# A change to a kernel

A Trainium2 kernel in raw Bass. Each change is traced through the code before it is run; then its result is given, and at the end why.

## The inputs

From the reference program:

~~~python
D_MODEL = 1024
BATCH = 1
SEQ = 512
DEPTH = 1
CTX_LEN = 256
GRID_W = 64
CHUNK = 64
N_DIR = 2
GLA_HEADS = 4
GLA_DK = 64
GLA_DV = 128
GLA_RANK = 16
GLA_TAU = 16.0
GLA_QK = GLA_HEADS * GLA_DK
GLA_V = GLA_HEADS * GLA_DV
GDN_HEADS = 4
GDN_DK = 128
GDN_DV = 128
GDN_QK = GDN_HEADS * GDN_DK
GDN_V = GDN_HEADS * GDN_DV
CONV_K = 3
CONV_CH = 2 * GDN_QK + GDN_V
EPS = 1e-6
SPLIT_SIZES = (GLA_QK, GLA_QK, GLA_V, GLA_V, N_DIR * GLA_RANK,
               GDN_QK, GDN_QK, GDN_V, GDN_V, N_DIR * GDN_HEADS, N_DIR * GDN_HEADS,
               2 * D_MODEL)
D_IN = sum(SPLIT_SIZES)
DEPTH_2 = 2
HEAD_DIM = 64
NSA_HEADS = 4
NSA_KV_HEADS = 1
CMP_LEN = 32
CMP_STRIDE = 16
CMP_HIDDEN = 128
SEL_BLOCK = 64
SEL_TOP = 16
NSA_WINDOW = 512
MLA_HEADS = 4
MLA_Q_RANK = 256
MLA_KV_RANK = 128
MLA_NOPE = 64
MLA_ROPE = 32
MLA_V = 64
ROPE_THETA = 10000.0
SWA_HEADS = 8
SWA_KV_HEADS = 1
SWA_WINDOW = 128
REL_BUCKETS = 32
REL_MAX_DIST = 512
N_BIAS_HEADS = NSA_HEADS + SWA_HEADS
NEG = -1e30
def setup_inputs(seed=0):
    out = dict(first_inputs(seed))
    for name, value in second_inputs(seed + 1).items():
        if name != "x":
            out[name + "_2"] = value
    return out
def setup_inputs(seed=0):
    import zlib
    import numpy as np
    out = dict(_drawn_inputs(seed))
    spreads = {}
    factors = {'c_ctx': 2.693,
     'gla_ub': 5.999,
     'gla_onorm': 4.464,
     'gdn_onorm': 4.427,
     'b_gate': 4.251,
     'mla_q_norm_2': 3.016,
     'swa_sinks_2': 6.147}
    for name, (base, spread) in spreads.items():
        noise = np.random.default_rng([zlib.crc32(name.encode()), seed]).standard_normal(out[name].shape)
        drawn = base * np.exp(spread * noise) if base else spread * noise
        out[name] = __import__('jax').numpy.asarray(drawn.astype(out[name].dtype))
    for name, factor in factors.items():
        out[name] = (out[name] * factor).astype(out[name].dtype)
    return out
~~~

## The kernel

This version passes the check below. Parts that the changes do not touch are left out, as marked.

~~~python
import itertools
import numpy as np
import concourse.bass as bass
from concourse import mybir
F32 = mybir.dt.float32
ACT = mybir.ActivationFunctionType
ALU = mybir.AluOpType
AX = mybir.AxisListType
EPS = 1e-6
NEG = -1e30
AQ, AK, AV, AG, ALR, BQ, BK, BV, BG, BB, MG = 0, 256, 512, 1024, 1536, 1568, 2080, 2592, 3104, 3616, 3632
N_Q, N_KV, N_G, M_CQ, M_CKV, M_KR, S_Q, S_KV, ZC = 0, 256, 640, 652, 908, 1036, 1068, 1580, 1708
C_ID, C_SEL, C_TRI, C_ONES, C_BLK, C_LVL, C_NST, C_INC, C_EYE, C_ROPE, C_OK, C_REV, C_HEAD, C_FOLD, C_BB = 0, 128, 130, 386, 514, 642, 1410, 1538, 1666, 1730, 1858, 1859, 1987, 1991, 2023
C_N = 2039
class Count:
    def __init__(self):
        self.n, self.at, self.final = 0, {}, False
# ... lines 18 to 26 left out
        self.at[name] = self.n
# ... lines 28 to 30 left out
class Lane:
    def __init__(self, eng, sem=None, count=None):
        self.go, self.sem, self.count, self.seen = eng, sem, count, {}
    def wait_ge(self, sem, value):
        if value > self.seen.get(sem, 0):
            self.seen[sem] = value
            self.go.wait_ge(sem, value)
# ... lines 38 to 42 left out
class Banks:
    def __init__(self, whole):
        self.whole, self.banks = whole, [whole[:, 512 * i:512 * i + 512] for i in range(8)]
        self.k, self.ring, self.of, self.before, self.emptied = 0, list(range(8)), {}, {}, {}
    def begin(self):
        self.k, self.ring, self.now = 0, list(range(8)), {}
    def take(self, t, *name, bank=None):
        b = bank
        if b is None:
            b = self.ring[self.k % len(self.ring)]
            self.k += 1
        self.wait_empty(t, b, name)
        self.of[name] = b
        return self.banks[b]
    def wait_empty(self, t, b, name):
        if b in self.now:
            for sem, value in self.emptied.get(self.now[b], ()):
                t.wait_ge(sem, value)
        self.now[b] = name
    def take_two(self, t, *name, bank):
        for b in (bank, bank + 1):
            self.wait_empty(t, b, name)
        self.of[name] = bank
        return self.two(*name)
    def two(self, *name):
        b = self.of.get(name, 0)
        return self.whole[:, 512 * b:512 * b + 1024]
    def __getitem__(self, name):
        return self.banks[self.of.get(name, 0)]
    def empty(self, sem, count, *name):
        self.emptied[name] = self.emptied.get(name, ()) + ((sem, count.n),)
def program(nc, I, out):
    nc_allow = nc.allow_non_contiguous_dma(reason="small strided loads")
    nc_allow.__enter__()
    sv, sa, sg, st = (nc.alloc_semaphore(f"{e}_finished") for e in ("vector", "scalar", "gpsimd", "tensor"))
    nv, na, ng, nt = Count(), Count(), Count(), Count()
# ... lines 79 to 97 left out
    ps = Banks(nc.alloc_psum_tensor("PS", [128, 4096], F32))
    def mm(t, o, l, r, s, p):
        return t.matmul(o, l, r, start=s, stop=p, skip_group_check=True)
    RS, SLOT = 3, 4096
    ring = sb(RS * SLOT)
# ... lines 103 to 158 left out
    cst = sb(C_N)
    ident = cst[:, C_ID:C_ID + 128]
    sel = cst[:, C_SEL:C_SEL + 2]
    tri = [cst[:, C_TRI + 128 * n:C_TRI + 128 * n + 128] for n in range(2)]
# ... lines 163 to 218 left out
    def setup_s(s):
        s.go.dma_start(cinv[:, :, 0], I["c"][0].rearrange("(p t) -> p t", t=8)).then_inc(s_c, 16)
        s.go.dma_start(cinv[:, :, 1], I["c_ctx"].rearrange("(p t) -> p t", t=8)).then_inc(s_c, 16)
        s.go.dma_start(cst[:, 0:C_TRI], I["consts"][:, 0:C_TRI]).then_inc(s_cst, 16)
# ... lines 223 to 227 left out
        for half, ks in ((0, (0, 2)), (1, (1, 3))):
# ... lines 229 to 232 left out
            sl = slice(4 * half, 4 * half + 4)
            s.go.dma_start(aq[:, sl, :], wl[1][0][0][:, sl, :]).then_inc(s_ring[ring_slot(1)] if half else s_aq, 16)
        s.go.dma_start(cst[:, C_TRI:], I["consts"][:, C_TRI:]).then_inc(s_cst2, 16)
# ... lines 236 to 240 left out
    def setup_t(t):
# ... lines 242 to 251 left out
        for i, (k, lo, hi) in enumerate(BIAS):
            p = ps.take(t, "brow", k, lo, bank=i)
            mm(t.go, p[0:13, 0:hi - lo], rt[0:33, 0:13], oh[0:33, 640 * k + lo:640 * k + hi], True, True).then_inc(st, nt("brow", k, lo))
        ps.ring = [4, 5, 6, 7]
        def mod(k):
            t.wait_ge(s_wm[k], 16)
            p = ps.take(t, "mod", k, bank=k // 2 if k % 2 else None)
# ... lines 259 to 262 left out
        def mod_turned(k):
            t.wait_ge(sv, nv["mrow", k])
            p = ps.take(t, "modT", k, bank=2 + k // 2 if k % 2 else None)
# ... lines 266 to 276 left out
        ps.ring = list(range(8))
# ... lines 278 to 296 left out
    def low_rank(t, half):
        w, = weights(t, 0)
        for lo, hi in XC:
            hx, h = (hT, "hT") if lo else (hC, "hC")
            b = 4 if lo else 5
            p = ps.banks[b] if half else ps.take(t, "alr", lo, bank=b)
# ... lines 303 to 311 left out
    def queries(t, a, t0, t1):
        w, = weights(t, 1) if t0 >= 4 else wviews(1)
        t.wait_ge(s_aq, 16)
        p = ps.banks[6 + a] if t0 else ps.take(t, "aq", a, bank=6 + a)
# ... lines 316 to 323 left out
    def rsq_g(g, o, *name):
        g.wait_ge(sv, nv[("rsq",) + name])
        g.do.tensor_tensor(o, o, mhalf_c[0:o.shape[0], :].to_broadcast([o.shape[0], o.shape[1]]), ALU.pow).then_inc(sg, ng("rsq", *name))
    def setup_v(v):
# ... lines 328 to 341 left out
        v.do.scalar_tensor_tensor(out=bg, in0=vc("bmod", 8, 8), scalar=1.0, in1=vc("norm_g", 0, 8), op0=ALU.add, op1=ALU.mult).then_inc(sv, nv())
# ... lines 343 to 346 left out
        def turned(k):
            c = slice(4 * (k % 2), 4 * (k % 2) + 4)
            A_, B_ = (x.rearrange("p (j m) -> p j m", j=2)[:, :, c] for x in (modA, modB))
            bm, g_, bg_ = (x.unsqueeze(1).to_broadcast([128, 2, 4]) for x in (vc("bmod", 4 * (k % 2), 4), vc("norm_g", 4 * (k % 2), 4), bg[:, c]))
# ... lines 351 to 390 left out
    def setup_a(a):
# ... lines 392 to 399 left out
        a.do.activation(csv[:, :, 0:2], cinv, ACT.Silu, bias=0.0, scale=1.0).then_inc(sa, na("silu_c"))
# ... lines 401 to 403 left out
        for k, lo, hi in BIAS:
            a.wait_ge(st, nt["brow", k, lo])
            a.do.activation(brow[0:13, 640 * k + lo:640 * k + hi], ps["brow", k, lo][0:13, 0:hi - lo], ACT.Copy, bias=0.0, scale=1.0).then_inc(sa, na("brow"))
            ps.empty(sa, na, "brow", k, lo)
        for m in range(1, 8, 2):
            a.wait_ge(st, nt["hT", m])
            a.do.activation(hT[:, m, :], ps["hT", m][:, :], ACT.Copy, bias=0.0, scale=1.0).then_inc(sa, na())
            ps.empty(sa, na, "hT", m)
        for m in range(1, 8, 2):
            a.wait_ge(st, nt["hC", m])
            a.do.activation(hC[:, m, :], ps["hC", m][:, 0:256], ACT.Copy, bias=0.0, scale=1.0).then_inc(sa, na())
# ... lines 415 to 452 left out
    M = Space(gap_lo, hT_end, gap_hi)
    yaT = M(2048).rearrange("p (h n) -> p h n", h=4)
    beta = M(48).rearrange("p (a k) -> p a k", a=6)
    glog = M(48).rearrange("p (a k) -> p a k", a=6)
    mark2 = (M.a, M.b)
    aqT = M(1024).rearrange("p (a n) -> p a n", a=2)
    akT = M(1536).rearrange("p (a n) -> p a n", a=2)
    alrT = M(768)
    av = M(3072).rearrange("p (a n) -> p a n", a=6)
    oA = M(2048).rearrange("p (a n) -> p a n", a=4)
    up = M(512)
    rm = M(1536).rearrange("p (a n) -> p a n", a=2)
    tabs = M(16)
    u = M(48).rearrange("p (a k) -> p a k", a=6)
    u2 = M(48).rearrange("p (a k) -> p a k", a=6)
    gmark = (M.a, M.b)
    U = M(3072).rearrange("p (q n) -> p q n", q=4)
    E = M(3072).rearrange("p (q n) -> p q n", q=4)
    Bch = U.rearrange("p q (c s) -> p q c s", s=64)
# ... lines 472 to 479 stand in the diff
    SP_ = rmf[:, 0:512].rearrange("p (a k n) -> p a k n", a=2, k=2)
    AT = rmf[:, 512:1536].rearrange("p (b a h n) -> p b a h n", b=2, a=2, h=2)
    gate = [up, alrT[:, 0:512], M(512), M(512)]
    last = [63, 0]
    s_up, s_tabs = landing("gla_up"), landing("gdn_tabs")
    XC = ((256, 768), (0, 256))
    UQ = [(q, lo, hi) for q in range(4) for lo, hi in ((0, 512), (512, 768))]
    def step_of(n, step):
        return step if n == 0 else (3 - step if step < 4 else 15 - step)
    def gla_s(s):
# ... lines 490 to 494 left out
        s.go.dma_start(tabs[:, 0:8], I["gdn_a_log"][0:1].rearrange("a n h -> a (n h)").to_broadcast([128, 8])).then_inc(s_tabs, 16)
        s.go.dma_start(tabs[:, 8:16], I["gdn_dt_bias"][0:1].rearrange("a n h -> a (n h)").to_broadcast([128, 8])).then_inc(s_tabs, 16)
        for k in range(3, 7):
            load(s, k)
    def gla_t(t):
        low_rank(t, 1)
        queries(t, 0, 4, 8)
        ps.ring = list(range(7))
# ... lines 503 to 521 left out
        ps.ring = list(range(8))
        nt.mark("weights", 1)
        w, = weights(t, 2)
        for a in range(6):
            p = ps.take(t, "av", a)
            projN(t, p, w, 0, 512, a, ("av", a))
            if a == 2:
# ... lines 529 to 603 stand in the diff
        meet(v, "setup")
        def keys_of(a):
            for lo, hi in XC:
                v.wait_ge(st, nt["ak", a, lo])
                v.do.tensor_copy(akT[:, a, lo:hi], ps["ak", a, lo][:, 0:hi - lo]).then_inc(sv, nv())
                ps.empty(sv, nv, "ak", a, lo)
        def value(a):
            v.wait_ge(st, nt["av", a])
            v.do.tensor_copy(av[:, a, :], ps["av", a][:, :]).then_inc(sv, nv("av", a))
            ps.empty(sv, nv, "av", a)
# ... lines 614 to 624 left out
        pv = ps["bb",][:, 0:96].rearrange("p (a k) -> p a k", a=6)
        v.do.tensor_tensor(u, pv[:, :, 8:16], tabs[:, 8:16].unsqueeze(1).to_broadcast([128, 6, 8]), ALU.add).then_inc(sv, nv("dt"))
        ps.empty(sv, nv, "bb")
        v.do.tensor_scalar(beta, beta, 0.5, 0.5, ALU.mult, ALU.add).then_inc(sv, nv())
        keys_of(0)
        gla_sums_v(v, 0)
        gla_sums_v(v, 1)
        keys_of(1)
        gla_queries_v(v, 0)
        value(0)
# ... lines 635 to 647 stand in the diff
        qs = slice(2 * hp, 2 * hp + 2)
        v.wait_ge(sa, na["softplus"])
        v.do.scalar_tensor_tensor(out=U[:, qs, :], in0=U[:, qs, :], scalar=0.0, in1=E[:, qs, :], op0=ALU.min, op1=ALU.subtract).then_inc(sv, nv())
        x0, x1 = U[:, 2 * hp, :], U[:, 2 * hp + 1, ::-1]
        v.wait_ge(sg, ng["rm"])
        v.do.tensor_tensor_scan(x0, rm[:, 0, :], x0, 0.0, ALU.mult, ALU.add).then_inc(sv, nv())
        v.do.tensor_tensor_scan(x1, rm[:, 1, ::-1], x1, 0.0, ALU.mult, ALU.add).then_inc(sv, nv("b", hp))
        r0, r1 = Rf[:, 2 * hp, :, :], Rf[:, 2 * hp + 1, :, :]
        if hp == 0:
            v.do.scalar_tensor_tensor(out=u, in0=u, scalar=0.0, in1=u2, op0=ALU.max, op1=ALU.add).then_inc(sv, nv())
            v.do.scalar_tensor_tensor(out=glog, in0=u, scalar=-1.0, in1=tabs[:, 0:8].unsqueeze(1).to_broadcast([128, 6, 8]),
                                      op0=ALU.mult, op1=ALU.mult).then_inc(sv, nv())
        v.do.memset(Rf[:, qs, :, :], 0.0).then_inc(sv, nv())
        v.do.tensor_copy(r0[:, :, 1:4], Bch[:, 2 * hp, :, 15:63:16]).then_inc(sv, nv())
        v.do.tensor_copy(r1[:, :, 0:3], Bch[:, 2 * hp + 1, :, 16:64:16]).then_inc(sv, nv("r", hp))
    def gla_queries_v(v, hp):
        for n in range(2):
# ... lines 665 to 685 stand in the diff
    def gla_keys_v(v, hp):
        def times(n, j):
            reg, s0, s1 = key_region(hp, n, j)
            v.wait_ge(sa, na["key", hp, n, j])
# ... lines 690 to 696 stand in the diff
                reg, s0, s1 = key_region(hp, n, j)
                v.do.tensor_tensor(reg, Rf[:, q, 4:12, j:j + 1].to_broadcast([128, 8, s1 - s0]), Bch[:, q, 4:12, s0:s1],
                                   ALU.subtract).then_inc(sv, nv("key", hp, n, j))
                if j:
                    times(n, j - 1)
            times(n, 3)
    def gla_ends_v(v, hp):
        for n in range(2):
            q = 2 * hp + n
            kd = E[:, n, :]
            v.do.tensor_tensor(kd.rearrange("p (c s) -> p c s", s=64), Bch[:, q, :, last[n]:last[n] + 1].to_broadcast([128, 12, 64]),
# ... lines 708 to 714 stand in the diff
        v.wait_ge(sa, na["dec", hp])
        for step in range(11):
            for n in range(2):
# ... lines 718 to 742 stand in the diff
            a_.wait_ge(st, nt["aq", a])
            a_.do.activation(aqT[:, a, :], ps["aq", a][:, :], ACT.Copy, bias=0.0, scale=0.125).then_inc(sa, na())
            ps.empty(sa, na, "aq", a)
        def value(a):
            a_.wait_ge(st, nt["av", a])
            a_.do.activation(av[:, a, :], ps["av", a][:, :], ACT.Copy, bias=0.0, scale=1.0).then_inc(sa, na("av", a))
            ps.empty(sa, na, "av", a)
        query(0)
        a_.wait_ge(st, nt["bb"])
        pv = ps["bb",][:, 0:96].rearrange("p (a k) -> p a k", a=6)
        a_.do.activation(beta, pv[:, :, 0:8], ACT.Tanh, bias=0.0, scale=0.5).then_inc(sa, na("beta"))
        a_.wait_ge(sv, nv["u"])
        a_.do.activation(E, U, ACT.Abs, bias=0.0, scale=1.0).then_inc(sa, na())
        a_.do.activation(E, E, ACT.Exp, bias=0.0, scale=-1.0).then_inc(sa, na())
        a_.wait_ge(sv, nv["dt"])
        a_.do.activation(u2, u, ACT.Abs, bias=0.0, scale=1.0).then_inc(sa, na())
        a_.do.activation(u2, u2, ACT.Exp, bias=0.0, scale=-1.0).then_inc(sa, na())
        a_.wait_ge(s_tabs, 32)
        a_.do.activation(tabs[:, 0:8], tabs[:, 0:8], ACT.Exp, bias=0.0, scale=1.0).then_inc(sa, na())
        a_.do.activation(E, E, ACT.Ln, bias=one_c, scale=1.0).then_inc(sa, na())
        a_.do.activation(u2, u2, ACT.Ln, bias=one_c, scale=1.0).then_inc(sa, na("softplus"))
        query(1)
        for hp in range(2):
            for n in range(2):
                a_.wait_ge(sv, nv["b", hp])
                a_.do.activation(dec[:, 2 * hp + n, :], Bch[:, 2 * hp + n, :, last[n]], ACT.Exp, bias=0.0, scale=1.0 / 16).then_inc(sa, na("dec", hp))
        gla_queries_a(a_, 0)
        for n in range(2):
            gla_ends_a(a_, 0, n, exp=True)
        value(1)
        for n in range(2):
# ... lines 774 to 787 stand in the diff
        gla_out_a(a_, 1)
        na.mark("at", "gla")
    def gla_queries_a(a_, hp):
        for n in range(2):
            q = 2 * hp + n
            x1, x2 = E[:, 0, 0:512], E[:, 1, 0:512]
            a_.wait_ge(sv, nv["qx", q])
            a_.do.activation(x1, x1, ACT.Exp, bias=0.0, scale=1.0 / 16).then_inc(sa, na("qx1", q))
            a_.do.activation(x2, U[:, q, 256:768], ACT.Exp, bias=0.0, scale=1.0 / 16).then_inc(sa, na("qx2", q))
# ... lines 797 to 801 left out
                a_.do.activation(reg, reg, ACT.Exp, bias=0.0, scale=1.0 / 16).then_inc(sa, na("key", hp, n, j))
    def gla_ends_a(a_, hp, n, exp):
        if exp:
            a_.wait_ge(sv, nv["kx", hp, n])
            a_.do.activation(E[:, n, :], E[:, n, :], ACT.Exp, bias=0.0, scale=1.0 / 16).then_inc(sa, na("kd", hp, n))
            return
# ... lines 808 to 821 stand in the diff
        g.do.memset(up, 0.0).then_inc(sg, ng("up0"))
# ... lines 823 to 831 stand in the diff
    VT_ = Space(*mark2, gap_hi)
    KQ = VT_(5120).rearrange("p (g n) -> p g n", g=2)
    KT, QT = KQ[:, :, 0:1536], KQ[:, :, 1536:2560]
    oB = VT_(2048).rearrange("p (a n) -> p a n", a=4)
    VT_at = VT_.b
# ... lines 837 to 843 left out
    def head_norm_v(v, o, sq, s4, name):
# ... lines 845 to 849 left out
        v.do.tensor_tensor(sv4, ov.rearrange("p (k d) -> p k d", d=128), s4.unsqueeze(2).to_broadcast([128, 16, 128]), ALU.mult).then_inc(sv, nv())
# ... lines 851 to 862 left out
    def gated_a(a, yT, onorm, name):
        for h in range(4):
            a.wait_ge(st, nt["yT", name, h])
            a.do.activation(yT[:, h, :], ps["yT", name, h][:, :], ACT.Copy, bias=0.0, scale=onorm).then_inc(sa, na("y", name))
# ... lines 867 to 875 left out
    def ya_v(v):
        meet(v, "gla")
        head_norm_v(v, oA, sqA, s4A, "a")
        gated_v(v, sqA, gate, "ag", "a")
# ... lines 880 to 891 left out
    segs = [(head_of(X_, h)[:, lo // 64:hi // 64, :], sc) for X_, L, sc in ((QT, 512, 128 ** -0.5), (KT, 768, 1.0)) for h in range(4)
# ... lines 893 to 897 left out
    def conv_s(s):
        load(s, 7)
        s.go.dma_start(gt_bc, I["b_mod"][0:1, 2048:3072].to_broadcast([128, 1024])).then_inc(s_bgt, 16)
# ... lines 901 to 930 left out
    def decay_sums(t, c):
        p = ps["gam",] if c else ps.take(t, "gam")
        pv = p[:, 0:144].rearrange("p (q n a h c) -> p q n a h c", q=3, n=2, a=6, h=2)
        for n in range(2):
            for h2 in range(2):
                r = slice(64 * h2, 64 * h2 + 64)
                for q, w, x_ in ((0, tri[n], glog), (1, blk, glog), (2, ident, beta)):
                    mm(t.go, pv[r, q, n, :, :, c], w[:, 64 * c:64 * c + 64], x_[:, :, 4 * n + h2:4 * n + 4:2], True, True)
        x = mm(t.go, p[:, 256 + 48 * c:304 + 48 * c], blk[:, 64 * c:64 * c + 1].to_broadcast([128, 128]), glog, True, True)
        if c:
            x.then_inc(st, nt("gam"))
    def conv_a(a):
        meet(a, "ya")
        def from_psum(m):
            b = m % 2
            mid = cvec[:, 48 + m:49 + m]
            for lo, hi in ((256, 768), (0, 256)) if m >= 4 else ((256, 768),):
                p = ps["conv", m, lo]
                a.wait_ge(st, nt["conv", m, lo])
                a.do.activation(CI[:, b, lo:hi], p[:, 0:hi - lo], ACT.Copy, bias=0.0, scale=1.0).then_inc(sa, na())
                a.do.activation(CO[:, b, lo:hi], p[:, 0:hi - lo], ACT.Copy, bias=0.0, scale=mid).then_inc(sa, na("taps", m))
                ps.empty(sa, na, "conv", m, lo)
        from_psum(0)
        for m in range(12):
# ... lines 955 to 958 left out
            a.do.activation(head_of((QT, KT, VT)[m // 4], m % 4), by64(CO[:, m % 2, lo:768]), ACT.Silu, bias=0.0, scale=1.0).then_inc(sa, na("silu", m))
# ... lines 960 to 967 left out
        for h in range(4):
            a.wait_ge(st, nt["bg", h])
            a.do.activation(gateB[h], ps["bg", h][:, :], ACT.Silu, bias=0.0, scale=1.0).then_inc(sa, na("bg", h))
            ps.empty(sa, na, "bg", h)
        na.mark("at", "conv")
    def conv_v(v):
        meet(v, "ya")
        for m in range(12):
# ... lines 976 to 997 left out
            if m == 8:
                for k, (xv, sc) in enumerate(segs):
                    if sc != 1.0:
                        v.wait_ge(sa, na["l2", k])
                        v.do.scalar_tensor_tensor(out=xv, in0=xv, scalar=sc, in1=by64(sqs[k]), op0=ALU.mult, op1=ALU.mult).then_inc(sv, nv())
        nv.mark("at", "conv")
    def conv_g(g):
# ... lines 1005 to 1009 left out
        for k, (xv, sc) in enumerate(segs):
            if sc == 1.0:
# ... lines 1012 to 1034 left out
    SS_ = D(1024)
# ... lines 1036 to 1058 left out
    def over64(x):
        return x.unsqueeze(2).to_broadcast([128, 4, 64])
    def mask4(x):
        return x.unsqueeze(1).to_broadcast([128, 4, 64])
    def rows(h):
        return slice(64 * (h % 2), 64 * (h % 2) + 64)
    def blk_of(h, c, w=64, n=0):
        b = 4 * n + 2 * (h // 2) + c
        return slice(w * b, w * b + w)
# ... lines 1068 to 1077 left out
    def cols(h, c, at=0):
        b = at + 64 * (2 * c + h // 2)
        return slice(b, b + 64)
    def by_chunk(x):
        return x.rearrange("p (c h j) -> p c h j", c=2, h=2)
    def over_chunk(x):
        return x.rearrange("p (h c) -> p c h", h=2).unsqueeze(3).to_broadcast([128, 2, 2, 64])
# ... lines 1085 to 1087 left out
    def dense_of(k, step):
        if k == 0:
            return 1 + step % 2
        if k == 6:
            return 2 * (step % 2 == 0)
# ... lines 1093 to 1120 left out
    def delta_t(t):
# ... lines 1122 to 1136 left out
        for a in TILES:
            p = ps.take(t, "kk", a)
            pv = p.rearrange("p (h c s j) -> p h c s j", h=2, c=2, s=2)
# ... lines 1140 to 1158 left out
        def main(n, k_, a):
            for k in range(1, 6):
# ... lines 1161 to 1172 left out
                t.wait_ge(sg, ng["x1", n, k_])
# ... lines 1174 to 1280 left out
    def delta_v(v):
        meet(v, "conv")
        p = ps["gam",]
        pv = p[:, 0:144].rearrange("p (q n a k) -> p q n a k", q=3, n=2, a=6)
        v.wait_ge(st, nt["gam"])
        v.do.tensor_copy(gam, pv[:, 0]).then_inc(sv, nv("gam"))
        v.do.tensor_tensor(ed, pv[:, 1], gam, ALU.subtract).then_inc(sv, nv("ed"))
        v.do.tensor_copy(be, pv[:, 2]).then_inc(sv, nv("be"))
        v.wait_ge(sa, na["eg"])
        v.do.scalar_tensor_tensor(out=nbe, in0=eg, scalar=-1.0, in1=be, op0=ALU.mult, op1=ALU.mult).then_inc(sv, nv())
# ... lines 1291 to 1315 left out
        def main(n, k_, a):
            for k in range(1, 6):
                v.wait_ge(st, nt["y", n, k_, k])
                v.do.tensor_tensor(b4(YH[n]), b4(ps.two("y", n, k_, k)[:, prod_at(k):prod_at(k) + 256]), mask4(level[n][k]), ALU.mult).then_inc(sv, nv("yh", n, k_, k))
# ... lines 1320 to 1337 left out
        def chain(k_):
# ... lines 1339 to 1341 left out
            for half in range(2):
# ... lines 1343 to 1369 left out
                if i < 11:
                    v.wait_ge(st, nt["sn", i])
                    for h2 in range(2):
                        dst = SS_.rearrange("p (k e d) -> p k e d", k=4, e=2)[:, :, h2, :]
                        p = ps["sn", i, h2].rearrange("p (k d) -> p k d", k=4)
                        if i == 0:
                            v.do.tensor_copy(dst, p).then_inc(sv, nv("state", i))
                        else:
                            for n in range(2):
                                v.wait_ge(sg, ng["sd", n, i])
                            v.do.tensor_tensor(dst, p, dst, ALU.add).then_inc(sv, nv("state", i))
# ... lines 1381 to 1410 left out
    def delta_a(a_):
        meet(a_, "conv")
        a_.wait_ge(sv, nv["gam"])
        a_.do.activation(eg, gam, ACT.Exp, bias=0.0, scale=1.0).then_inc(sa, na("eg"))
        a_.wait_ge(sv, nv["ed"])
        a_.do.activation(ed, ed, ACT.Exp, bias=0.0, scale=1.0).then_inc(sa, na("ed"))
        a_.wait_ge(st, nt["gam"])
        a_.wait_ge(sv, nv["be"])
        for c in range(2):
            src = ps["gam",][:, 256 + 48 * c:304 + 48 * c].rearrange("p (a n h) -> p a n h", a=6, n=2)
            for n in range(2):
                a_.do.activation(decd[:, n, :, :, c], src[:, :, n, :], ACT.Exp, bias=0.0, scale=1.0).then_inc(sa, na("dec"))
# ... lines 1423 to 1427 left out
        for a in TILES:
            for name, dst in (("kN", KNd), ("vN", VK)):
                a_.wait_ge(st, nt[name, a])
                a_.do.activation(dst[:, a, :], ps[name, a][:, :], ACT.Copy, bias=0.0, scale=1.0).then_inc(sa, na(name, a))
# ... lines 1432 to 1435 left out
        def main(n, k_, a):
            for k in range(1, 5):
                yield
                a_.wait_ge(st, nt["xx", n, k_, k])
                a_.do.activation(XX[n], ps.two("xx", n, k_, k)[:, new_at(k):new_at(k) + 512], ACT.Copy, bias=0.0, scale=1.0).then_inc(sa, na("xx", n, k_, k))
# ... lines 1441 to 1449 left out
            a_.do.activation(Ud[n], ps["uu", n, k_][:, :], ACT.Copy, bias=0.0, scale=1.0).then_inc(sa, na("uu", n, k_))
# ... lines 1451 to 1455 left out
            a_.do.activation(WT[n], ps["ww", n, k_][:, :], ACT.Copy, bias=0.0, scale=1.0).then_inc(sa, na("ww", k_))
# ... lines 1457 to 1467 left out
    def delta_g(g):
        meet(g, "conv")
        g.wait_ge(sv, nv["be"])
        g.wait_ge(sa, na["dec"])
# ... lines 1472 to 1493 left out
        def first_level(n, k_):
            if k_:
                g.wait_ge(st, nt["xx", n, k_ - 1, 5])
            g.do.tensor_tensor(b4(XX[n][:, 0:256]), b4(Ad[n][k_ % 2]), mask4(level[1 - n][0]), ALU.mult).then_inc(sg, ng("x1", n, k_))
# ... lines 1498 to 1575 left out
    def yb_a(a_):
        meet(a_, "delta")
        for p in range(4):
# ... lines 1579 to 1581 left out
            a_.do.activation(G1[p % 2], ps["g7", p, 0][:, 0:256], ACT.Copy, bias=0.0, scale=1.0).then_inc(sa, na("g1", p))
# ... lines 1583 to 1733 left out
    def first_of_seven(a_, o, name, p):
        a_.wait_ge(st, nt[(*name, p, 1)])
        a_.do.activation(o, ps[(*name, p, 1)][:, :], ACT.Copy, bias=0.0, scale=1.0).then_inc(sa, na(*name, p))
# ... lines 1737 to 1767 left out
    def wo_s(s):
# ... lines 1769 to 1771 left out
        s.go.dma_start(fg, I["final_g"].rearrange("(a n) -> a n", a=1).to_broadcast([128, 1024])).then_inc(s_fg, 16)
        load_pre(s, 0)
        for k in range(13):
            h, first, n, _ = bias_of(k)
            s.go.dma_start(skew[k][:, 0:n], skewed(h, first, n)).then_inc(s_skew, 16)
        for k in range(18, 21):
            load(s, k)
    def load_pre(s, l):
        s.go.dma_start(pre_row[l], I["norm_pre_2"][l:l + 1, :].to_broadcast([128, 1024])).then_inc(s_pre, 16)
# ... lines 1781 to 1787 left out
    def turned_row_a(a_, l, a):
        for i in range(2):
            a_.wait_ge(st, nt["h2", l, a, i])
            a_.do.activation(hT2[:, 4 * i:4 * i + 4, 128 * a:128 * a + 128], ps["h2", l, a, i][:, :].rearrange("p (m n) -> p m n", m=4),
                             ACT.Copy, bias=0.0, scale=1.0).then_inc(sa, na("h2", l, a))
# ... lines 1793 to 1806 left out
    def wo_v(v):
# ... lines 1808 to 1811 left out
        def gated_sum(p, i, x, a, j):
# ... lines 1813 to 1819 left out
            v.do.tensor_tensor(xv, xv, Co, ALU.add).then_inc(sv, nv("x1", a))
        def row(a):
            v.wait_ge(sa, na["x1", a])
            rsq_v(v, s4[:, a:a + 1], s4[:, a:a + 1], 1.0 / 1024, "x1", a)
            v.do.scalar_tensor_tensor(out=XR[:, a, :], in0=XR[:, a, :], scalar=s4[:, a:a + 1], in1=fg, op0=ALU.mult, op1=ALU.mult).then_inc(sv, nv("x2", a))
        for p in range(2):
            gated_sum(p, 2, P1o[p], 2 * p, 0)
        for p in range(2):
# ... lines 1828 to 1841 left out
            v.do.tensor_tensor(xv, xv, Co, ALU.add).then_inc(sv, nv("x1", 2 * p + 1))
# ... lines 1843 to 1846 left out
    def wo_a(a_):
# ... lines 1848 to 1850 left out
        for p in range(2):
            for a in (2 * p, 2 * p + 1):
                a_.wait_ge(sv, nv["x1", a])
                a_.do.activation(tmp, XR[:, a, :], ACT.Square, bias=0.0, scale=1.0, accum_out=s4[:, a:a + 1]).then_inc(sa, na())
                na.mark("x1", a)
            for a in (2 * p, 2 * p + 1):
                a_.wait_ge(sv, nv["x2", a])
                norm_row_a(a_, a, tmp)
                na.mark("xn", a)
            if p == 0:
                for k in range(13):
                    n, dst = bias_of(k)[2:]
                    a_.wait_ge(st, nt["bias", k])
                    src = ps["bias", k][:, 0:n]
                    a_.do.activation(dst, src if k < 5 else src.rearrange("p (b j) -> p b j", b=2), ACT.Copy, bias=0.0, scale=1.0).then_inc(sa, na())
# ... lines 1866 to 1883 left out
        v.do.scalar_tensor_tensor(out=xns[l][:, a, :], in0=XR[:, a, :], scalar=nsm[:, a:a + 1], in1=pre_row[l], op0=ALU.mult, op1=ALU.mult).then_inc(sv, nv("xrow", l, a))
# ... lines 1885 to 1912 left out
    NJP, NJT, NJS = 5, 3, 8
    PT_at = At.b
    PT = [At(1024).rearrange("p (e n) -> p e n", e=2) for _ in range(NJT)]
# ... lines 1916 to 1936 left out
    def two_s(s, l):
# ... lines 1938 to 1943 left out
        s.go.dma_start(sinks, I["swa_sinks_2"][l:l + 1, :].to_broadcast([128, 8])).then_inc(s_sk, 16)
# ... lines 1945 to 1950 left out
        for dst, c in ((uk, 0), (uv, 64)):
            s.go.dma_start(dst.rearrange("p (h c) -> p h c", h=4), wukv[:, :, c:c + 64]).then_inc(s_up2, 16)
        s.go.dma_start(wc2, I["cmp_w2_2"][l].rearrange("k p n -> p k n")).then_inc(s_up2, 16)
        s.go.dma_start(pst, I["norm_post_2"][l:l + 1, :].to_broadcast([128, 1024])).then_inc(s_pst, 16)
        for k in range(w0 + 3, w0 + 10):
            load(s, k)
        if l == 0:
            load(s, w0 + 10)
            s.wait_ge(st, nt["pv", 0, NJ - 1])
# ... lines 1960 to 1973 left out
    def two_t(t, l):
# ... lines 1975 to 2051 left out
        for e in range(2):
            p = ps.take(t, "kn", l, e)
            mm(t.go, p[:, :], uk[:, 128 * e:128 * e + 128], ckT, True, True).then_inc(st, nt("kn", l, e))
# ... lines 2055 to 2077 left out
    def out_gate(t, l, m, i, bank=None):
# ... lines 2079 to 2090 left out
        v.do.scalar_tensor_tensor(out=z, in0=z, scalar=1.0, in1=ps["sz", l, m][:, :], op0=ALU.add, op1=ALU.mult).then_inc(sv, nv())
# ... lines 2092 to 2095 left out
    def two_v(v, l):
# ... lines 2097 to 2116 left out
        v.do.tensor_scalar(bias_c[:, :, 128:129], sinks.unsqueeze(2), -1.0, None, ALU.mult).then_inc(sv, nv())
# ... lines 2118 to 2129 left out
        for dst, r0 in ((KS, 0), (KW, 64)):
            for r1 in (0, 64):
                v.do.tensor_copy(dst[r1:r1 + 64, :], ps["ksw", l][r0:r0 + 64, :]).then_inc(sv, nv())
# ... lines 2133 to 2144 left out
            v.do.tensor_copy(HP[kv], ps["hp", l, kv][:, 0:128]).then_inc(sv, nv("hp", l, kv))
            ps.empty(sv, nv, "hp", l, kv)
        for kv in range(2):
# ... lines 2148 to 2151 left out
            else:
                v.do.scalar_tensor_tensor(out=HS4[:, :, 0:31], in0=HS[1][:, 0:31].unsqueeze(1).to_broadcast([128, 4, 31]), scalar=1.0,
                                          in1=hs.unsqueeze(1).to_broadcast([128, 4, 31]), op0=ALU.add, op1=ALU.mult).then_inc(sv, nv("hs", l, kv))
            ps.empty(sv, nv, "hs", l, kv)
        for kv in range(2):
# ... lines 2157 to 2160 left out
            else:
                v.do.scalar_tensor_tensor(out=VC, in0=ps["c", l, 1][:, 0:64].unsqueeze(1).to_broadcast([128, 4, 64]), scalar=0.5,
                                          in1=head.unsqueeze(2).to_broadcast([128, 4, 64]), op0=ALU.mult, op1=ALU.mult).then_inc(sv, nv())
# ... lines 2164 to 2173 left out
    def rope_v(v, x1, x2, nh):
# ... lines 2175 to 2177 left out
        v.do.tensor_tensor(r[0], x1, tab(ropc), ALU.mult).then_inc(sv, nv())
        v.do.tensor_tensor(r[1], x2, tab(rops), ALU.mult).then_inc(sv, nv())
        v.do.tensor_tensor(r[2], x2, tab(ropc), ALU.mult).then_inc(sv, nv())
        v.do.tensor_tensor(r[3], x1, tab(rops), ALU.mult).then_inc(sv, nv())
        v.do.tensor_tensor(x1, r[0], r[1], ALU.subtract).then_inc(sv, nv())
        v.do.tensor_tensor(x2, r[2], r[3], ALU.add).then_inc(sv, nv())
    def two_a(a_, l):
# ... lines 2185 to 2194 left out
        for r, q in ((slice(0, 64), slice(64, 128)), (slice(64, 128), slice(0, 64))):
            a_.do.activation(SKx[r, :], ps["sk", l][q, :], ACT.Copy, bias=0.0, scale=1.0).then_inc(sa, na("sk", l))
        a_.wait_ge(sv, nv["vn2", l])
        a_.do.activation(gt_, VN_[:, :, 128:140], ACT.Tanh, bias=0.0, scale=0.5).then_inc(sa, na("gates", l))
        for a in range(2):
            a_.wait_ge(st, nt["q", l, a])
            a_.do.activation(qT[:, a, :], ps["q", l, a][:, :], ACT.Copy, bias=0.0, scale=-0.125).then_inc(sa, na())
            ps.empty(sa, na, "q", l, a)
        a_.wait_ge(st, nt["kvc", l])
        for kv in range(2):
            r0 = 64 * kv
            a_.do.activation(KC2[kv][0:64, :], ps["kvc", l][r0:r0 + 64, :], ACT.Copy, bias=0.0, scale=1.0).then_inc(sa, na())
            a_.do.activation(KC2[kv][64:128, 0:511], ps["kvc", l][r0:r0 + 64, 1:512], ACT.Copy, bias=0.0, scale=1.0).then_inc(sa, na("kvc", l))
        ps.empty(sa, na, "kvc", l)
        for a in range(4):
            a_.wait_ge(st, nt["sq", l, a])
            a_.do.activation(SQ[:, a, :], ps["sq", l, a][:, :], ACT.Copy, bias=0.0, scale=-0.125).then_inc(sa, na())
# ... lines 2212 to 2216 left out
        a_.do.activation(QR.rearrange("p a h n -> p (a h n)"), ps["qr", l][:, :], ACT.Copy, bias=0.0, scale=-(96 ** -0.5)).then_inc(sa, na("qr", l))
        ps.empty(sa, na, "qr", l)
        for what, dst, scale in (("qn", QM, -(96 ** -0.5)), ("kn", KM, 1.0)):
# ... lines 2220 to 2384 left out
    def out_of_psum(e_, sem, count, write, l, j, e):
# ... lines 2386 to 2391 left out
        if e == "both":
            src, dst = p.rearrange("p (e n) -> p e n", e=2)[:, :, 0:w_], PT[j % NJT][:, :, 0:w_]
        else:
            src, dst = p[:, 0:w_], PT[j % NJT][:, e, 0:w_]
        write(dst, src).then_inc(sem, count("pT", l, j, e))
        ps.empty(sem, count, "pT", l, j, e)
    def attn_v(v, l):
# ... lines 2399 to 2412 left out
        def least_cmp(qb):
# ... lines 2414 to 2417 left out
            pv = ps["scc", l, qb][:, 0:128].rearrange("p (h c) -> p h c", h=4)[:, :, 0:nc]
# ... lines 2419 to 2646 left out
    same = (i[:, None] // 64) == (i[None, :] // 64)
# ... lines 2648 to 2697 left out
~~~

## The check

Each version is built for the chip and then run in the instruction-level simulator with its race detector on. The run must end, and the outputs must be finite and agree with the reference within bounds. A version can fail by a data race, a semaphore race, a deadlock, NaN or inf, wrong values, a read of memory that it has not written, or a refusal by the build. The simulator fills memory that was never written with NaN and refuses most reads of bytes that still belong to an earlier tile.

## Change 1, to the kernel above

~~~diff
--- before.py
+++ after.py
@@ -472,8 +472,8 @@
     KN = E.rearrange("p q n -> p (q n)")[:, 1536:3072].rearrange("p (a t n) -> p a t n", a=2, t=6)
     Rf = M(192).rearrange("p (q c i) -> p q c i", q=4, i=4)
     dec = M(48).rearrange("p (q c) -> p q c", q=4)
-    QP = M(2048).rearrange("p (a h n) -> p a h n", a=2, h=2)
-    QE = M(2048).rearrange("p (a h n) -> p a h n", a=2, h=2)
+    QP = M(2048).rearrange("p (b a n) -> p b a n", b=2, a=2)
+    QE = M(2048).rearrange("p (b a n) -> p b a n", b=2, a=2)
     KI = M(4096).rearrange("p (a i t) -> p a i t", a=2, i=4)
     SH = M(2048).rearrange("p (a c n) -> p a c n", a=2, c=8)
     rmf = rm.rearrange("p a n -> p (a n)")
@@ -529,75 +529,76 @@
                 gla_ends_t(t, 0)
         nt.mark("weights", 2)
         w, = weights(t, 3)
-        ps.ring = [0, 1, 2, 3]
         def gate_tile(a):
-            p = ps.take(t, "ag", a, bank=4 + a)
+            p = ps.take(t, "ag", a, bank=(6, 6, 7, 6)[a])
             projN(t, p, w, 0, 512, 2 + a, ("ag", a))
-        gla_chain_t(t, 0)
+        gla_sums_t(t, 0)
         gate_tile(0)
+        gla_ends_t(t, 1, (7, 0, 1, 2))
+        gla_scores_t(t, 0)
         gla_out_t(t, 0)
-        gate_tile(1)
-        gla_ends_t(t, 1)
-        gate_tile(2)
-        gla_chain_t(t, 1)
-        gate_tile(3)
+        gla_sums_t(t, 1)
+        for a in range(1, 4):
+            gate_tile(a)
         nt.mark("weights", 3)
+        gla_scores_t(t, 1)
         gla_out_t(t, 1)
         ps.ring = list(range(8))
         nt.mark("at", "gla")
-    def gla_ends_t(t, hp):
+    def gla_ends_t(t, hp, banks=(None,) * 4):
         for n in range(2):
             t.wait_ge(sv, nv["kd", hp, n])
             for a0, a1 in ((0, 4), (4, 6)):
-                p = ps.take(t, "kn", hp, n, a0)
+                p = ps.take(t, "kn", hp, n, a0, bank=banks[2 * n + a0 // 4])
                 for a in range(a0, a1):
                     x = t.go.transpose(p[:, 128 * (a - a0):128 * (a - a0) + 128], E[:, n, 128 * a:128 * a + 128], ident)
                 x.then_inc(st, nt("kn", hp, n, a0))
-    def gla_chain_t(t, hp):
-        for step in range(12):
+    def gla_sums_t(t, hp):
+        for n in range(2):
+            t.wait_ge(sa, na["kn", hp, n, 4])
+        t.wait_ge(sv, nv["av", 4])
+        t.wait_ge(sa, na["av", 5])
+        p = [[ps.take(t, "ds", hp, n, b, bank=3 * n + b) for b in range(3)] for n in range(2)]
+        for first in range(2):
+            for step in range(first, 11, 2):
+                for n in range(2):
+                    c = step_of(n, step)
+                    a, par = c // 2, c % 2
+                    r = slice(64 * par, 64 * par + 64)
+                    for h in range(2):
+                        x = mm(t.go, p[n][step // 4][64 * h:64 * h + 64, 128 * (step % 4):128 * (step % 4) + 128], KN[r, n, a, 64 * h:64 * h + 64],
+                               av[r, a, 128 * (2 * hp + h):128 * (2 * hp + h) + 128], True, True)
+                    if step in (3, 7, 9):
+                        x.then_inc(st, nt("ds", hp, n, step // 4))
+    def gla_scores_t(t, hp):
+        t.wait_ge(sv, nv["q", hp])
+        t.wait_ge(sv, nv["k", hp])
+        for a2 in range(2):
+            p = ps.take_two(t, "sc", hp, a2, bank=(6, 0)[a2]).rearrange("p (h x) -> p h x", h=2)
+            for a in (2 * a2, 2 * a2 + 1):
+                for n in range(2):
+                    for j in range(4):
+                        for par in range(2):
+                            tk, o = 128 * a + 64 * par, 128 * (a % 2) + 64 * n + 16 * j
+                            for h in range(2):
+                                r = slice(64 * h, 64 * h + 64)
+                                x = mm(t.go, p[64 * par:64 * par + 64, h, o:o + 16], KI[r, n, j, tk:tk + 64],
+                                       QP[r, hp, n, tk + 16 * j:tk + 16 * j + 16], True, True)
+            x.then_inc(st, nt("sc", hp, a2))
+    def gla_out_t(t, hp):
+        for a in range(4):
+            t.wait_ge(sv, nv["s", hp])
+            p = ps.take_two(t, "oa", hp, a, bank=(2, 4)[a % 2]).rearrange("p (h x) -> p h x", h=2)
             for n in range(2):
-                c = step_of(n, step)
-                a, par = c // 2, c % 2
-                r = slice(64 * par, 64 * par + 64)
-                t.wait_ge(sa, na["kn", hp, n, 4])
-                if a % 2 == 0:
-                    t.wait_ge(sv, nv["av", a])
-                else:
-                    t.wait_ge(sa, na["av", a])
-                p = ps.take(t, "ds", hp, step, n)
-                for h in range(2):
-                    x = mm(t.go, p[64 * h:64 * h + 64, 0:128], KN[r, n, a, 64 * h:64 * h + 64],
-                           av[r, a, 128 * (2 * hp + h):128 * (2 * hp + h) + 128], True, True)
-                x.then_inc(st, nt("ds", hp, step, n))
-                if step == 11:
-                    ps.empty(st, nt, "ds", hp, step, n)
-    def gla_out_t(t, hp):
-        def scores(a):
-            t.wait_ge(sv, nv["k", hp])
-            t.wait_ge(sv, nv["q", hp])
-            p = ps.take(t, "sc", hp, a)
-            pv = p[:, :].rearrange("p (n h r t) -> p n h r t", n=2, h=2, r=2)
-            for n in range(2):
-                qv = QP[:, n, :, 128 * a:128 * a + 128].rearrange("p h (r t) -> p h r t", r=2)
-                for j in range(4):
-                    x = mm(t.go, pv[:, n, :, :, 16 * j:16 * j + 16], KI[:, n, j, 128 * a:128 * a + 128],
-                           qv[:, :, :, 16 * j:16 * j + 16], True, True)
-            x.then_inc(st, nt("sc", hp, a))
-        scores(0)
-        for a in range(4):
-            if a < 3:
-                scores(a + 1)
-            t.wait_ge(sv, nv["at_", hp, a])
-            t.wait_ge(sv, nv["s", hp])
-            p = ps.take(t, "oa", hp, a)
-            for h in range(2):
                 for par in range(2):
                     tk = 128 * a + 64 * par
-                    for n in range(2):
-                        mm(t.go, p[64 * par:64 * par + 64, 128 * h:128 * h + 128], QE[:, n, h, tk:tk + 64],
-                           SH[:, n, 2 * a + par, :], n == 0, False)
+                    for h in range(2):
+                        r = slice(64 * h, 64 * h + 64)
+                        mm(t.go, p[64 * par:64 * par + 64, h, 0:128], QE[r, hp, n, tk:tk + 64], SH[r, n, 2 * a + par, :], n == 0, False)
+            t.wait_ge(sv, nv["at_", hp, a])
+            for h in range(2):
                 for n in range(2):
-                    x = mm(t.go, p[:, 128 * h:128 * h + 128], AT[:, a % 2, n, h, :],
+                    x = mm(t.go, p[:, h, 0:128], AT[:, a % 2, n, h, :],
                            av[:, 2 + a, 128 * (2 * hp + h):128 * (2 * hp + h) + 128], False, n == 1)
             x.then_inc(st, nt("oa", hp, a))
     def gla_v(v):
@@ -635,13 +636,13 @@
         gla_ends_v(v, 0)
         value(2)
         gla_keys_v(v, 0)
+        gla_queries_v(v, 1)
+        gla_ends_v(v, 1)
         value(4)
-        gla_chain_v(v, 0)
+        gla_states_v(v, 0)
         gla_out_v(v, 0)
-        gla_ends_v(v, 1)
-        gla_queries_v(v, 1)
-        gla_chain_v(v, 1)
         gla_keys_v(v, 1)
+        gla_states_v(v, 1)
         gla_out_v(v, 1)
         nv.mark("at", "gla")
     def gla_sums_v(v, hp):
@@ -665,21 +666,14 @@
             q = 2 * hp + n
             x1, x2 = E[:, 0, 0:512], E[:, 1, 0:512]
             if hp:
-                v.wait_ge(st, nt["kn", hp, 1, 4])
+                v.wait_ge(st, nt["kn", 0, 1, 4])
             v.do.tensor_tensor(x1.rearrange("p (c s) -> p c s", s=16), U[:, q, 256:768].rearrange("p (c s) -> p c s", s=16),
                                Rf[:, q, 4:12, :].rearrange("p c i -> p (c i)").unsqueeze(2).to_broadcast([128, 32, 16]),
                                ALU.subtract).then_inc(sv, nv("qx", q))
             v.wait_ge(sa, na["qx1", q])
-            v.wait_ge(sg, ng["zero"])
-            if hp:
-                v.wait_ge(st, nt["oa", 0, 3])
-            for h in range(2):
-                r = slice(64 * h, 64 * h + 64)
-                v.do.tensor_tensor(QP[r, n, h, :], x1[r, :], aqT[r, hp, :], ALU.mult).then_inc(sv, nv())
+            v.do.tensor_tensor(QP[:, hp, n, :], x1, aqT[:, hp, :], ALU.mult).then_inc(sv, nv())
             v.wait_ge(sa, na["qx2", q])
-            for h in range(2):
-                r = slice(64 * h, 64 * h + 64)
-                v.do.tensor_tensor(QE[r, n, h, :], x2[r, :], aqT[r, hp, :], ALU.mult).then_inc(sv, nv("q", hp))
+            v.do.tensor_tensor(QE[:, hp, n, :], x2, aqT[:, hp, :], ALU.mult).then_inc(sv, nv("q", hp))
     def key_region(hp, n, j):
         s0, s1 = (0, 16 * j + 16) if n == 0 else (16 * j, 64)
         return KI[:, n, j, :].rearrange("p (c s) -> p c s", s=64)[:, :, s0:s1], s0, s1
@@ -690,7 +684,7 @@
             v.do.tensor_tensor(reg, reg, akT[:, hp, 256:768].rearrange("p (c s) -> p c s", s=64)[:, :, s0:s1], ALU.mult).then_inc(sv, nv("k", hp))
         v.wait_ge(sg, ng["zero"])
         if hp:
-            v.wait_ge(st, nt["oa", 0, 3])
+            v.wait_ge(st, nt["sc", 0, 1])
         for n in range(2):
             q = 2 * hp + n
             for j in range(4):
@@ -708,7 +702,7 @@
                                Bch[:, q, :, :], ALU.subtract).then_inc(sv, nv("kx", hp, n))
             v.wait_ge(sa, na["kd", hp, n])
             v.do.tensor_tensor(kd, kd, akT[:, hp, :], ALU.mult).then_inc(sv, nv("kd", hp, n))
-    def gla_chain_v(v, hp):
+    def gla_states_v(v, hp):
         cur = [None, None]
         if hp:
             v.wait_ge(st, nt["oa", 0, 3])
@@ -718,25 +712,31 @@
                 c = step_of(n, step)
                 nx = step_of(n, step + 1)
                 dst = SH[:, n, nx - 4, :] if step >= 3 else SP_[:, n, step % 2, :]
-                p = ps["ds", hp, step, n]
-                v.wait_ge(st, nt["ds", hp, step, n])
+                p = ps["ds", hp, n, step // 4][:, 128 * (step % 4):128 * (step % 4) + 128]
+                v.wait_ge(st, nt["ds", hp, n, step // 4])
                 if step == 0:
-                    v.do.tensor_copy(dst, p[:, 0:128]).then_inc(sv, nv("s", hp))
+                    v.do.tensor_copy(dst, p).then_inc(sv, nv("s", hp))
                 else:
-                    v.do.scalar_tensor_tensor(out=dst, in0=cur[n], scalar=dec[:, 2 * hp + n, c:c + 1], in1=p[:, 0:128],
+                    v.do.scalar_tensor_tensor(out=dst, in0=cur[n], scalar=dec[:, 2 * hp + n, c:c + 1], in1=p,
                                               op0=ALU.mult, op1=ALU.add).then_inc(sv, nv("s", hp))
                 cur[n] = dst
-                ps.empty(sv, nv, "ds", hp, step, n)
+                if step in (3, 7, 10):
+                    ps.empty(sv, nv, "ds", hp, n, step // 4)
     def gla_out_v(v, hp):
+        v.wait_ge(sg, ng["between"])
+        m = cst[:, C_INC:C_INC + 128].rearrange("p (n q) -> p n q", n=2).unsqueeze(2)
         for a in range(4):
-            pw = ps["sc", hp, a][:, :].rearrange("p (n h t) -> p n h t", n=2, h=2)
-            v.wait_ge(st, nt["sc", hp, a])
+            v.wait_ge(st, nt["sc", hp, a // 2])
             if a >= 2:
                 v.wait_ge(st, nt["oa", hp, a - 2])
-            for n in range(2):
-                v.do.tensor_tensor(AT[:, a % 2, n, :, :], pw[:, n, :, :], tri[n].unsqueeze(1).to_broadcast([128, 2, 128]),
-                                   ALU.mult).then_inc(sv, nv("at_", hp, a))
-            ps.empty(sv, nv, "sc", hp, a)
+            elif hp:
+                v.wait_ge(st, nt["oa", 0, 3])
+            sc = ps.two("sc", hp, a // 2).rearrange("p (h x) -> p h x", h=2)[:, :, 128 * (a % 2):128 * (a % 2) + 128]
+            sc = sc.rearrange("p h (n q) -> p n h q", n=2)
+            for r in (slice(0, 64), slice(64, 128)):
+                v.do.tensor_tensor(AT[r, a % 2, :, :, r], sc[r], m[r].to_broadcast([64, 2, 2, 64]), ALU.mult).then_inc(sv, nv("at_", hp, a))
+            if a % 2:
+                ps.empty(sv, nv, "sc", hp, a // 2)
     def gla_a(a_):
         meet(a_, "setup")
         def query(a):
@@ -774,14 +774,19 @@
             gla_ends_a(a_, 0, n, exp=False)
         gla_keys_a(a_, 0)
         value(3)
-        value(5)
-        gla_out_a(a_, 0)
+        gla_queries_a(a_, 1)
         for n in range(2):
             gla_ends_a(a_, 1, n, exp=True)
+        value(5)
+        a_.wait_ge(st, nt["ag", 0])
+        a_.do.activation(gate[0], ps["ag", 0][:, :], ACT.Copy, bias=0.0, scale=1.0).then_inc(sa, na("ag0"))
+        ps.empty(sa, na, "ag", 0)
+        for n in range(2):
             gla_ends_a(a_, 1, n, exp=False)
-        gla_queries_a(a_, 1)
+        gla_out_a(a_, 0)
         gla_keys_a(a_, 1)
-        for a in range(4):
+        a_.do.activation(gate[0], gate[0], ACT.Silu, bias=0.0, scale=1.0).then_inc(sa, na("ag", 0))
+        for a in range(1, 4):
             a_.wait_ge(st, nt["ag", a])
             a_.do.activation(gate[a], ps["ag", a][:, :], ACT.Silu, bias=0.0, scale=1.0).then_inc(sa, na("ag", a))
             ps.empty(sa, na, "ag", a)
@@ -808,14 +813,16 @@
         for a0, a1 in ((0, 4), (4, 6)):
             a_.wait_ge(st, nt["kn", hp, n, a0])
             if hp:
-                a_.wait_ge(st, nt["ds", 0, 11, 1])
+                a_.wait_ge(st, nt["ds", 0, 1, 2])
             a_.do.activation(KN[:, n, a0:a1, :], ps["kn", hp, n, a0][:, 0:128 * (a1 - a0)].rearrange("p (a n) -> p a n", n=128),
                              ACT.Copy, bias=0.0, scale=1.0).then_inc(sa, na("kn", hp, n, a0))
             ps.empty(sa, na, "kn", hp, n, a0)
     def gla_out_a(a_, hp):
         for a in range(4):
             a_.wait_ge(st, nt["oa", hp, a])
-            a_.do.activation(oA[:, a, 256 * hp:256 * hp + 256], ps["oa", hp, a][:, 0:256], ACT.Copy, bias=0.0, scale=1.0).then_inc(sa, na())
+            a_.do.activation(oA[:, a, 256 * hp:256 * hp + 256].rearrange("p (h n) -> p h n", h=2),
+                             ps.two("oa", hp, a).rearrange("p (h n) -> p h n", h=2)[:, :, 0:128],
+                             ACT.Copy, bias=0.0, scale=1.0).then_inc(sa, na())
             ps.empty(sa, na, "oa", hp, a)
     def gla_g(g):
         meet(g, "setup")
@@ -823,9 +830,9 @@
         g.do.memset(rm, 1.0).then_inc(sg, ng())
         g.do.memset(rm[:, 0, 0:768:64], 0.0).then_inc(sg, ng())
         g.do.memset(rm[:, 1, 63:768:64], 0.0).then_inc(sg, ng("rm"))
-        g.do.memset(QP, 0.0).then_inc(sg, ng())
-        g.do.memset(QE, 0.0).then_inc(sg, ng())
         g.do.memset(KI, 0.0).then_inc(sg, ng("zero"))
+        g.wait_ge(sv, nv["b", 1])
+        g.do.memset(AT, 0.0).then_inc(sg, ng("between"))
         ng.mark("at", "gla")
     ya = Space(*gmark, gap_hi)
     sqA, s4A = ya(2048), ya(16)
~~~

### Trace

1. Hunks in order.
- QP and QE become [p, b=hp, a=n, 512]; each stays 2048 columns.
- Tensor program: `gla_chain_t` becomes `gla_sums_t` (banks 0-5, "ds" per bank), and the scores move out of `gla_out_t` into `gla_scores_t` (bank pairs 6-7 and 0-1). `gla_out_t` uses pairs 2-3 and 4-5. Gate tiles use 6,6,7,6. `gla_ends_t` takes explicit banks, and the ring restriction goes.
- Vector order: queries and ends of hp=1 move ahead of `value(4)`.
- `gla_queries_v`: wait changed to `nt["kn", 0, 1, 4]`; waits on "zero" and "oa" removed; unmasked products.
- `gla_keys_v`: waits on ("sc",0,1).
- `gla_states_v`: reads 128-column pieces of a bank.
- `gla_out_v`: diagonal 64x64 blocks, mask from C_INC, waits on "between".
- Scalar order changes, "ag0" copy added, KN wait renamed, oA evacuated from two banks.
- GpSimd: QP/QE memsets removed, AT memset added after ("b",1).

2. Are the ds marks late enough? `step_of(0, s)=s`, `step_of(1, s)=3-s` or `15-s`. Pass first=0 runs steps 0,2,4,6,8,10; pass first=1 runs 1,3,5,7,9. Bank b=0 holds steps 0-3 and is last written at 3; b=1 at 7; b=2 holds 8,9,10 and is last written at 9, since 10 ran in the first pass. `if step in (3, 7, 9)` marks exactly these. `x` is the h=1 matmul, and the Trainium skill says matmuls complete in program order. Vector waits on `step // 4` = 0,1,2 and empties at 3,7,10, its own last read of each bank.

3. Do two row tiles share a bank at once? In pass 0, n=0 has par 0 (c even) in banks 0-2, and n=1 has par 1 (c=3,1,11,9,7,5) in banks 3-5. The next pass flips both. At the turn, step 10 is in banks 2 and 5, step 1 in 0 and 3; bank 2 is next written at step 9, after sixteen other matmuls. In the scores the row tile is `r`=64h and the bank is h of the pair; in `gla_out_t` likewise. So each bank sees one row tile per group, which meets the PSUM page's warning about row tiles. The full-K AT matmuls follow in order over all rows.

4. Accumulation in `gla_out_t`: n=0, par=0 starts in quadrants 0-1 of bank h, par=1 in quadrants 2-3; the zero region is bank x quadrants, so neither start clears the other. n=1 adds, then AT adds with start False over all 128 partitions. Both parities are set by then. The sums: every ds matmul is a single start, which clears bits and not data, so its bank neighbours survive.

5. Bank handovers, hp=0. Sums on 0-5 wait for earlier holders. gate 0 goes to 6. kn(1) goes to 7,0,1,2; banks 0-2 held ds(0,0,b), emptied by `gla_states_v(v, 0)`. The index `2*n + a0//4` gives 0..3. Scores a2=0 take 6-7: ag 0 emptied by the scalar copy, kn(1,0,0) by `gla_ends_a(a_, 1, n, exp=False)`. a2=1 takes 0-1: kn, same evacuation. oa a=0 takes 2-3 (kn(1,1,4), ds(0,1,0)), a=1 takes 4-5; a=2 needs oa 0 emptied by `gla_out_a(a_, 0)`.

6. hp=1: sums need 0-1 (sc(0,1), emptied at a=3 in `gla_out_v`) and 2-5 (oa 2, 3, by scalar). gate 1 on 6 and gate 2 on 7 need sc(0,0), emptied at a=1; gate 3 on 6 needs ag 1, emptied by scalar after `gla_keys_a(a_, 1)`. Scores(1) on 6-7 need ag 3 and ag 2; on 0-1 need ds(1,0,0) and (1,0,1), from `gla_states_v(v, 1)`. Every release exists.

7. Is there a cycle? Tensor at `gla_sums_t(0)` waits av 4 (vector, after kd 1) and av 5 (scalar, after kd exp 1). Vector's `gla_queries_v(v, 1)` needs kn(0,1,4), issued on tensor inside the av loop, earlier; scalar's `gla_queries_a(a_, 1)` needs only qx. Scalar then waits ag 0, kn(1), oa(0) in the order tensor issues them. kn(1) needs states_v(0), which needs only ds(0). Vector `gla_out_v(0)` at a=2 waits oa(0,0), which needs at_ up to a=0 from the printed count names; nv["at_",0,0] precedes that wait. Vector keys(1) wait sc(0,1); scalar keys(1) follow oa(0). `gla_states_v(1)` needs ds(1), issued before gates 1-3, so gate 3's wait on scalar does not feed back. No cycle.

8. E overwritten early? For hp=1 queries write E[:,0:2] after kn(0,1,4), the last transpose reading them. Scalar's x2 write follows `nv["qx", q]`, itself after that wait, and for q=3 after vector's QE read for q=2. `gla_ends_v(v, 1)` writes E only after vector's own x1, x2 reads. KN lies in E columns 1536-3071; scalar rewrites it after ("ds",0,1,2), the last matmul of all the hp=0 sums.

9. Removed memsets and waits: `QP[:, hp, n, :]` and QE write all 128 partitions and 512 columns, so no unwritten bytes are read; hp has its own slice, so the dropped oa wait guarded a reuse that no longer exists. KI: `gla_keys_v` still waits "zero", and ("sc",0,1) is after the last hp=0 read of KI. SH for hp=1 still waits oa(0,3).

10. AT off-diagonals: who writes them? `g.do.memset(AT, 0.0)` after nv["b", 1], the last scan reading rm; AT is rmf 512:1536 and SP_ 0:512, disjoint. Vector waits "between" before its first AT write and tensor waits "at_", so the zeros reach tensor through vector. Later writes touch only `AT[r, ..., r]`. Reuse: a>=2 waits oa(hp,a-2), and hp=1 with a<2 waits oa(0,3).

11. Score indices: tk=128a+64par, o=128(a%2)+64n+16j, greatest end 256 of 512. Keys of chunk par land on partitions 64par..; vector reads `sc[r]` as [64,n,h,q] and writes columns r, the same block the former 128x128 mask kept. m comes from C_INC, inside the same DMA `cst[:, C_TRI:]` as the tri it replaces, so its landing is covered equally. Whether C_INC holds key-row, query-column inclusive masks on both halves is in lines left out; its name and width 2x64 agree with it. One PSUM input per vector instruction, three free dims.

12. gate[0] is `up`: the scalar copy waits ag 0, after tensor's earlier matmuls reading `up`; Silu follows in place through `do` and carries ("ag",0), which the later reader names. "weights" 3 is marked after all gate tiles.

13. No fault follows from the printed lines. The riskiest new access is the AT product with its zeroed off-diagonal blocks, closed by `v.wait_ge(sg, ng["between"])`; the remaining uncertainty is the unseen content of C_INC. The forecast is that the version should pass.

Verdict before the run: it passes the check (chance of passing: 84 in 100).

### Result

The version failed with a data race.

~~~text
PsumBankConflict: PSUM bank conflict (core 0): PE WRITE(PS) and the earlier PE WRITE(PS) both use PSUM bank 0, partitions 0-31, and nothing orders them: the earlier instruction is PE instruction #246 and engine PE is only synchronized with PE instructions through #241. PSUM collision: two Tensor Engine matmuls from different row tiles (stationary operands at SBUF partitions 0 and 64, tiling mode 64x64) write the same PSUM bank quadrant (partitions 0-63 and 0-63) without ordering. The PE array runs different row tiles of one tiling mode concurrently; on trn2 this is NRT error 1004 (PSUM_COLLISION) at 4 or more fp32 columns per matmul and silently wrong sums at 1-2 columns.
Prior Instruction I-365 :  PE Matmult out=[dt.float32@PS_set+256:[[4096, 64], [1, 128]]] in=[dt.float32@AR_set+21779:[[53184, 64], [1, 128]], dt.float32@AR_set+40499:[[53184, 64], [1, 64]]] start_tensor_calc=True stop_tensor_calc=True tile_size=(64, 64) tile_position=(0, 0) 
Current Instruction I-385 :  PE Matmult out=[dt.float32@PS_set+128:[[4096, 64], [1, 128]]] in=[dt.float32@AR_set+3425043:[[53184, 64], [1, 128]], dt.float32@AR_set+3444147:[[53184, 64], [1, 64]]] start_tensor_calc=True stop_tensor_calc=True tile_size=(64, 64) tile_position=(64, 0) 
~~~

## Trying a fix

The message sets two TensorE writes against each other in bank 0, partitions 0-63. I-365 is `gla_sums_t` step 2, n=0, h=0: offset 256, rows 0-63 (tile_position (0, 0)). I-385 is step 1, n=0, h=0: offset 128, rows 64-127 (tile_position (64, 0)). Three matmuls of step 2 and sixteen of steps 4 to 10 lie between them, but no wait does. The change packed both parities into one bank, and `for first in range(2)` only separates them in issue order; distance and in-order completion do not order row tiles. All six banks flip tile at that turn, for both hp. One repair is a completion wait on TensorE itself there. Step 10 ends the first pass, so its increment covers every bank with the packing kept. The printed scores and outputs keep one 64-row tile per bank.

~~~diff
--- before.py
+++ after.py
@@ -561,4 +561,6 @@
         p = [[ps.take(t, "ds", hp, n, b, bank=3 * n + b) for b in range(3)] for n in range(2)]
         for first in range(2):
+            if first:
+                t.wait_ge(st, nt["ds_pass", hp])
             for step in range(first, 11, 2):
                 for n in range(2):
@@ -571,4 +573,6 @@
                     if step in (3, 7, 9):
                         x.then_inc(st, nt("ds", hp, n, step // 4))
+                    elif step == 10:
+                        x.then_inc(st, nt("ds_pass", hp))
     def gla_scores_t(t, hp):
         t.wait_ge(sv, nv["q", hp])
~~~

The second pass now starts only after step 10 of both directions has finished, so no bank of 0 to 5 receives two row tiles without ordering. The increments precede the wait in the same program, so it cannot block itself. The new name is counted in issue order and leaves the "ds" marks at 3, 7 and 9. Remaining risks are the unseen C_INC layout, the left-out body of `Count`, and a later fault hidden by this one. Chance of passing: 80 in 100.

The patched version passed the check.

The run confirms that the wait on `nt["ds_pass", hp]` orders the two passes, and that no second fault was hidden behind the first; the patched version was not run on a chip. The patch cures the fault and keeps the packed banks. It gives up any overlap of the second pass with the tail of the first, on all six banks at once. The bank choice `bank=3 * n + b` is another place to mend.

## Why change 1 failed

The rule that decides the case is in the Trainium skill's page "PSUM — Partial Sum Buffer": different row tiles must not write one bank at the same time, and software has to order them. Queue order alone is not enough. Before the change, the choice of bank kept one row tile per bank within a chain.

Whether a chip would be harmed is unclear. An actual overlap of 128-column writes would raise error 1004 by that page, but the skill's page on TensorE measures matmuls ending in program order, which makes overlap across this gap doubtful.

The trace in hindsight. Step 3 went wrong. It saw that "The next pass flips both" and still concluded that "each bank sees one row tile per group", taking distance in the queue for ordering.

Its count of sixteen holds from the turn, for steps 1, 3, 5 and 7. Counted from step 10 of n=0, the two for n=1 make it 18. Neither count orders the writes.

Working bank 0 by hand would have shown it: columns 0 and 256 from one row tile, then 128 and 384 from the other.

In the kernel before the change, the ring of banks 0 to 3 came round every two steps, so each bank kept one `n` and one step parity, and with them one row tile. Its `ps.take(t, "ds", hp, step, n)` also waited through `wait_empty` for the vector read of the previous holder. Step 13's finding of no fault falls with step 3. The patched version supplies the missing wait at the turn between the passes.

To carry over. When matmuls of partial contraction height are regrouped into shared PSUM banks, list the row tile of every write per bank and quadrant across all passes, and require a wait, not queue distance, wherever the row tile changes within one tiling mode.
